# A change to a kernel

A Trainium2 kernel in raw Bass. Each change is traced through the code before it is run; then its result is given, and at the end why.

## The inputs

From the reference program:

~~~python
D_MODEL = 1024
BATCH = 1
SEQ = 256
DEPTH = 2
CHUNK = 64
N_MEM = 256
N_BRANCH = 5
BRANCH_WIDTH = D_MODEL // 2
N_HEADS = 4
HEAD_DIM = BRANCH_WIDTH // N_HEADS
SB_BLOCK = 128
GMLP_BLOCK = 128
GM_GROUPS = 4
CONV_WIDTH = 4
ROPE_BASE = 10000.0
EPS = 1e-6
_first_inputs = first_inputs
_narrow_inputs = first_inputs
XA_HEADS = 4
XA_HD = D_MODEL // XA_HEADS
W_A = D_MODEL
H_A = 8
HD_A = W_A // H_A
CONV_A = 4
C_RG = 8.0
W_B = D_MODEL // 2
POOL_WINDOWS = (2, 4, 8, 16)
G_B = len(POOL_WINDOWS)
HD_B = W_B // G_B
IN_AB = 2 * W_A + W_B
OUT_AB = W_A + W_B
CONV_C = 31
D_FF = 3 * D_MODEL
CONV_F = 3
N_EVEN = (DEPTH + 1) // 2
N_ODD = DEPTH // 2
_drawn_inputs = setup_inputs
def setup_inputs(seed=0):
    out = dict(first_inputs(seed))
    for name, value in second_inputs(seed + 1).items():
        if name != "x":
            out[name + "_2"] = value
    return out
def setup_inputs(seed=0):
    import zlib
    import numpy as np
    out = dict(_drawn_inputs(seed))
    spreads = {}
    factors = {'ab_norm_2': 6.898,
     'a_conv_b_2': 4.79,
     'a_gate_x_b_2': 8.0,
     'a_gate_a_b_2': 8.0,
     'b_group_b_2': 8.0,
     'c_norm_2': 25.709,
     'c_b_pw1_2': 47.451,
     'c_dw_b_2': 36.162,
     'c_ln_g_2': 33.012,
     'c_ln_b_2': 64.0,
     'c_b_pw2_2': 52.904,
     'xa_norm_2': 8.0,
     'xa_mem_norm_2': 8.0,
     'f_norm_2': 4.029,
     'f_dw_b_2': 8.0,
     'final_norm_2': 7.738}
    for name, (base, spread) in spreads.items():
        noise = np.random.default_rng([zlib.crc32(name.encode()), seed]).standard_normal(out[name].shape)
        drawn = base * np.exp(spread * noise) if base else spread * noise
        out[name] = jnp.asarray(drawn.astype(out[name].dtype))
    for name, factor in factors.items():
        out[name] = (out[name] * factor).astype(out[name].dtype)
    return out
~~~

## The kernel

This version passes the check below. Parts that the changes do not touch are left out, as marked.

~~~python
import concourse.bass as bass
import numpy as np
from concourse import mybir
from contextlib import ExitStack
F32 = mybir.dt.float32
F32R = mybir.dt.float32r
I32 = mybir.dt.int32
ACT = mybir.ActivationFunctionType
ALU = mybir.AluOpType
AX = mybir.AxisListType
P = 128
S, D = 256, 1024
NT, KD = S // P, D // P
# ... lines 14 to 20 left out
BANKS = 8
# ... lines 22 to 40 left out
    for at, inner, valid, other in ((C_LKM, -1.0, 0.0, -1.0), (C_NB, 0.0, -BIG, 0.0)):
# ... lines 42 to 48 left out
        at = C_DEC + 2 * P * h
# ... lines 50 to 75 left out
    def at(self, name, stage=None):
        return self.known[stage or self.stage, name] if self.known else 1
    def split_at(self, name, stage=None):
        return self.known["split", stage or self.stage, name] if self.known else 0
    def unit_at(self, name, stage=None):
        return self.known["unit", stage or self.stage, name] if self.known else 0
    def has(self, name, stage):
        return self.known is not None and (stage, name) in self.known
def build(nc, A, out, known):
    kn = known or [None] * 4
    now = [None]
    PC, SC, VC, GC = (Count(kn[i], now) for i in range(4))
    ctx = ExitStack()
    with ctx:
# ... lines 90 to 94 left out
        h_hi = sb("h_hi", [P, KD, S], F32R)
        h_lo = sb("h_lo", [P, KD, S], F32R)
# ... lines 97 to 121 left out
        st = sb("statistics", [P, 16, 8])
# ... lines 123 to 126 left out
        pe_done, act_done, vec_done, pool_done = (sem(n) for n in ("pe_done", "act_done", "vec_done", "pool_done"))
# ... lines 128 to 138 left out
        def feat(i, n=1):
            return sec(i, n).rearrange("p (j s) -> p j s", s=S)
# ... lines 141 to 144 left out
        def con(at, n=P):
# ... lines 146 to 152 left out
        H_HL = (h_hi, h_lo)
        M_HL = {"L0": (featr(17, 2), featr(19, 2)), "L1": (featr(13, 2), featr(15, 2)),
                "X": (featr(4, 2), featr(6, 2))}
        Y_HL = [(featr(18), featr(23)), (featr(0), featr(1))]
        YB_HL = (featr(13), featr(14))
        F_HL = [(featr(8), featr(10)), (featr(9), featr(11))]
# ... lines 159 to 172 left out
        for l in range(DEPTH):
            ORDER[f"L{l}"] = ((pick("cols", 0) if l == 0 else two("mk")) + four("hT") + (pick("cols", 1) if l == 0 else []) + two("sbq", "sbk") + pick("mlif", 0)
# ... lines 175 to 179 left out
                              + GATES(1) + two("xay") + GATES(2) + GATES(3) + two("yT4") + four("gate4", "up4") + pick("mgT", 0, 1) + pick("o", 0, 1) + pick("mgT", 2, 3) + pick("o", 2, 3))
            ORDER[f"X{l}"] = (pick("v", 2, 3) + four("hT", "q") + pick("s", 0, 1) + pick("p", 0, 1) + pick("s", 2, 3) + pick("oT", 0, 1)
                              + pick("p", 2, 3) + pick("o", 0, 1) + pick("oT", 2, 3) + pick("o", 2, 3))
            ORDER[f"F{l}"] = ((pick("k", 0, 1) if l == 0 else []) + four("hT", "o")
                              + [g for j in range(6) for g in two(f"g{j}", f"u{j}")])
        ORDER["AB"] = (pick("k", 0, 1) + four("hT") + two("pu") + four("rec") + pick("k", 2, 3) + two("pl")
                       + four("ga", "gx", "gate") + pick("v", 0, 1) + four("o"))
        ORDER["C"] = (pick("k", 2, 3) + four("hT") + pick("cb", 0) + pick("ca", 0) + pick("y", 0) + pick("cb", 1) + pick("ca", 1)
                      + pick("cb", 2) + pick("ca", 2) + pick("y", 1) + pick("cb", 3) + pick("ca", 3) + pick("cv", *CONV_PE)
# ... lines 189 to 191 left out
        last, touched, held = {}, [0] * BANKS, set()
        for stage in ("L0", "L1", "AB", "X0", "F0", "C", "X1", "F1"):
            for name, i in ORDER[stage]:
                if name in HELD:
                    b = PLACE[stage, HELD[name], i]
                    held.discard(b)
# ... lines 198 to 204 stand in the diff
                        held.add(b)
                    if (stage, name, i) == ("C", "v", 0):
                        held -= {PLACE[stage, "y", 0], PLACE[stage, "y", 1]}
                    if (stage[0], name, i) == ("X", "oT", 1):
                        held -= {PLACE[stage, "v", 2], PLACE[stage, "v", 3]}
                PLACE[stage, name, i] = b
                last[b] = (stage, name, i)
# ... lines 212 to 217 stand in the diff
            return b[:, :].rearrange("p (j s) -> p j s", j=2)
        def quarters(b):
# ... lines 220 to 315 left out
        def splitter(C, emit):
# ... lines 317 to 325 left out
            def past(name, i, more, stage=None):
                if known:
                    up_to(PC.split_at((name, i), stage) + more)
# ... lines 329 to 331 left out
        def _(sp):
# ... lines 333 to 335 left out
            for n, (split, src) in enumerate(UNITS):
# ... lines 337 to 342 left out
                dst = raw[:, r, 0:k * m].rearrange("p (k m) -> p k m", k=k)
                if m < 64:
                    with nc.allow_non_contiguous_dma(reason="eight gate columns"):
                        sp.dma_start(dst, src).then_inc(raw_full[r], 16)
                else:
                    sp.dma_start(dst, src).then_inc(raw_full[r], 16)
            sp.wait_ge(vec_done, VC.at("final0", "end"))
            sp.dma_start(out[0][0:P, :], rows_of(0)[:, 0, :]).then_inc(out_done, 16)
            sp.wait_ge(act_done, SC.at("half", "end"))
# ... lines 352 to 356 left out
        def _(pool):
# ... lines 358 to 409 left out
            pool.wait_ge(pe_done, PC.at(("cols", 0), "L0"))
            for dst, src in todo:
                pool.dma_start(dst, src).then_inc(rows2_in, 16)
            assert len(todo) * 16 == ROWS2
            for l in range(DEPTH):
                GC.enter(f"L{l}")
                if l:
                    pool.wait_ge(pe_done, PC.at(("up4", 3), "L0"))
                    pool.dma_start(arena[:, 17:19, :], A["mem_2"][0].rearrange("(t p) d -> p t d", p=P)).then_inc(mem2_in, 16)
                    pool.wait_ge(vec_done, VC.at("res", "L0"))
                    layer_rows(1)
                pool.wait_ge(act_done, SC.at("mlz"))
                nc.gpsimd.tensor_tensor(sec(10), sec(10), sec(9), ALU.mult).then_inc(pool_done, GC("mloz"))
            pool.wait_ge(pe_done, PC.at(("up4", 3), "L1"))
            pool.dma_start(sec(17), A["windows"]).then_inc(win_in, 16)
            pool.wait_ge(vec_done, VC.at("res", "L1"))
# ... lines 426 to 433 left out
            GC.enter("C")
            pool.wait_ge(pe_done, PC.at(("oT", 3), "X0"))
            diagonals(5, range(31))
            diagonals(7, range(16))
            pool.wait_ge(pe_done, PC.at(("o", 3), "F0"))
            diagonals(6, range(31))
            pool.wait_ge(pe_done, PC.at(("hT", 3)))
            diagonals(7, range(16, KEPT))
            ft = CONV_POOL
            pool.wait_ge(act_done, SC.at(f"tap{ft}"))
            yp = feat(16, 2)[:, ft, :]
            tap = junk[:, 0:S]
            for d in range(1, 31):
# ... lines 447 to 450 left out
                nc.gpsimd.tensor_tensor(yp[:, d:S], yp[:, d:S], tap[:, d:S], ALU.add)\
# ... lines 452 to 458 stand in the diff
        def _(act):
            def link(ins, *names):
                ins.then_inc(act_done, SC(*names))
                act.wait_ge(act_done, SC.n)
# ... lines 463 to 471 left out
            up_to, for_tile, past = splitter(SC, emit)
            def filled(name, i=0, more=None):
                if more is None:
                    for_tile(name, i)
                else:
                    past(name, i, more)
                act.wait_ge(pe_done, PC.at((name, i)))
                return bank(SC, name, i)
# ... lines 480 to 509 left out
            def next_norm(prev):
                log_exp_table()
                for n, t in pieces(prev):
                    if (n, t) == (1, 1):
                        past("o", 3, 2, prev)
                    act.wait_ge(vec_done, after_vec(f"res{n}{t}", prev))
                    square(xs[:, t, n * 512:(n + 1) * 512], "h", t, n)
                    if n:
# ... lines 518 to 528 stand in the diff
                         f"n_hi{k}")
            def rms(name, n):
# ... lines 531 to 533 left out
            def layer(l):
                SC.enter(f"L{l}")
# ... lines 536 to 761 left out
            for n in range(2):
                act.wait_ge(vec_done, after_vec(f"ya{n}"))
# ... lines 764 to 798 left out
            def ffn(l):
# ... lines 800 to 809 left out
                for j in range(6):
                    c = feat(j % 2)
                    if j >= 2:
                        act.wait_ge(vec_done, after_vec(f"h{j - 2}lo"))
# ... lines 814 to 874 left out
            act.wait_ge(vec_done, after_vec("gained", "F1"))
# ... lines 876 to 878 left out
        def _(dve):
            def link(ins, *names):
                ins.then_inc(vec_done, VC(*names))
                dve.wait_ge(vec_done, VC.n)
            tt, ts, stt = nc.vector.tensor_tensor, nc.vector.tensor_scalar, nc.vector.scalar_tensor_tensor
# ... lines 884 to 892 left out
            up_to, for_tile, past = splitter(VC, emit)
            def filled(name, i=0, more=None):
                if more is None:
                    for_tile(name, i)
                else:
                    past(name, i, more)
                dve.wait_ge(pe_done, PC.at((name, i)))
                return bank(VC, name, i)
            def after_act(name, stage=None):
                up_to(SC.split_at(name, stage))
                return SC.at(name, stage)
            def base(name, t, stage=None):
                dve.wait_ge(act_done, after_act(f"{name}.ss0{t}", stage))
                link(ts(st[:, 9, t:t + 1], st[:, 8, 2 * t:2 * t + 1], 1.0 / D, EPS, ALU.mult, ALU.add), f"{'next' if stage else name}.base{t}")
# ... lines 907 to 913 stand in the diff
                        base(name, t)
# ... lines 915 to 924 stand in the diff
                for k in range(KD):
                    dve.wait_ge(act_done, after_act(f"n_hi{k}"))
                    link(stt(dst[1][:, k, :], memT[:, k, :], c[:, col + k:col + k + 1], dst[0][:, k, :].bitcast(F32),
                             ALU.mult, ALU.subtract), *([f"n_lo{k // 2}"] if k % 2 else []))
            def low_of_bank(name, i, hi, lo, waits, *marks):
                b = halves(filled(name, i))
                dve.wait_ge(act_done, after_act(waits))
                link(tt(lo, b, hi.bitcast(F32), ALU.subtract), ("free", name, i), *marks)
            xn = rows_of(22)
            cosv, sinv = (trig[:, a].unsqueeze(2).to_broadcast([P, NT, H, 64]) for a in range(2))
            def angles():
# ... lines 936 to 940 left out
                for t in range(NT):
                    link(ts(ang[:, t, :], con(C_INV, 64), pos_f[:, t:t + 1], None, ALU.mult))
# ... lines 943 to 969 left out
            def layer(l):
# ... lines 971 to 1002 left out
                if l == 0:
                    hi, lo = M_HL["L0"]
                    for i in range(4):
                        b = halves(filled("memT", i))
                        for j in range(2):
                            k = 2 * i + j
                            dve.wait_ge(act_done, after_act(f"m_hi{k | 1}"))
# ... lines 1010 to 1059 left out
                dve.wait_ge(act_done, after_act("trig", "L0"))
# ... lines 1061 to 1116 left out
                for h in range(H):
                    b = halves(filled("xas", h))
                    link(nc.vector.tensor_reduce(st[:, 4, 2 * h:2 * h + 2], b, AX.X, ALU.max))
                    link(ts(st[:, 4, 2 * h:2 * h + 2], st[:, 4, 2 * h:2 * h + 2], -HD ** -0.5, None, ALU.mult), f"xamax{h}")
# ... lines 1121 to 1125 left out
                def y_low(b):
                    hi, lo = Y_HL[b % 2]
                    for i in range(2):
                        low_of_bank(f"yT{b}", i, hi[:, 2 * i:2 * i + 2, :], lo[:, 2 * i:2 * i + 2, :], f"yT{b}hi{i}", f"yT{b}lo{i}")
                def mg_low(*at):
                    for i in at:
                        low_of_bank("mgT", i, h_hi[:, 2 * i:2 * i + 2, :], h_lo[:, 2 * i:2 * i + 2, :], f"mgT{i}", f"mg_lo{i}")
                def merge(b, tiles=(0, 1, 2, 3)):
                    g = rows_of(8 if b % 2 == 0 else 19)
# ... lines 1135 to 1141 stand in the diff
                            link(tt(mv, u[:, :], gv, ALU.mult), ("free", f"up{b}", i), *marks)
                        else:
                            link(tt(gv, u[:, :], gv, ALU.mult), ("free", f"up{b}", i))
# ... lines 1145 to 1157 left out
                if l == 0:
                    mem_low(M_HL["L1"], 52 + 8, cols)
# ... lines 1160 to 1192 left out
            dve.wait_ge(act_done, after_act("pu"))
            dve.wait_ge(win_in, 16)
            src = feat(12)
            for d in range(4):
                w = 2 ** d
                dst = feat(13 + d % 2)
                link(tt(dst[:, d:4, w:S], src[:, d:4, w:S], src[:, d:4, 0:S - w], ALU.add))
                link(nc.vector.tensor_copy(dst[:, d:4, 0:w], src[:, d:4, 0:w]))
                rc = sec(17)[:, d * S:(d + 1) * S]
                link(tt(feat(16)[:, d, :], dst[:, d, :], rc, ALU.mult))
                link(tt(feat(16)[:, d, :], feat(16)[:, d, :], feat(12)[:, d, :], ALU.subtract), *(["pm"] if d == 3 else []))
                src = dst
# ... lines 1205 to 1214 left out
            for i in range(2):
                b = halves(filled("pl", i))
                for j in range(2):
                    g = 2 * i + j
# ... lines 1219 to 1225 stand in the diff
                link(tt(sec(8 + n), sec(8 + n), sec(2 + n), ALU.mult))
            for n in range(2):
                dve.wait_ge(act_done, after_act(f"a{n}"))
# ... lines 1229 to 1240 stand in the diff
                dve.wait_ge(act_done, after_act(f"ya{n}hi"))
                link(tt(h_lo[:, 4 * n:4 * n + 4, :], feat(10 + n), h_hi[:, 4 * n:4 * n + 4, :].bitcast(F32), ALU.subtract), f"ya{n}lo")
            residual("X0")
            def cross(l):
                VC.enter(f"X{l}")
                whole_norm(xs, xn, "h", "xn", based=True)
                low_part(COL_F[l], cols2)
                pr = sec(2, 2)
                def top(h):
                    b = halves(filled("s", h))
                    link(nc.vector.tensor_reduce(st[:, 4, 2 * h:2 * h + 2], b, AX.X, ALU.max))
                    link(ts(st[:, 4, 2 * h:2 * h + 2], st[:, 4, 2 * h:2 * h + 2], -1.0 / 16, None, ALU.mult), f"max{h}")
                def divide(h):
                    dve.wait_ge(act_done, after_act(f"e{h}"))
                    link(nc.vector.reciprocal(st[:, 5, 2 * h:2 * h + 2], st[:, 5, 2 * h:2 * h + 2]))
                    for t in range(NT):
                        v = pr[:, h * 512 + t * S:h * 512 + (t + 1) * S]
                        link(ts(v, v, st[:, 5, 2 * h + t:2 * h + t + 1], None, ALU.mult), *([f"pn{h}"] if t else []))
# ... lines 1259 to 1268 left out
            def ffn(l):
# ... lines 1270 to 1273 left out
                for j in range(6):
                    c = feat(j % 2)
                    for i in range(2):
                        b = halves(filled(f"g{j}", i))
                        for q in range(2):
                            f, ft = 2 * i + q, 4 * j + 2 * i + q
                            dve.wait_ge(act_done, after_act(f"tap{ft | 1}"))
                            for d in range(1, 3):
                                cc = w0 + 24 * (2 - d) + ft
                                last = d == 2 and q == 1
# ... lines 1284 to 1290 left out
                    dve.wait_ge(act_done, after_act(f"h{j}hi"))
# ... lines 1292 to 1298 left out
            def glu(i):
                b = halves(filled("ca", i))
                dve.wait_ge(act_done, after_act(f"cb{i}"))
# ... lines 1302 to 1307 left out
            def taps(i, between):
                acc = halves(bank(VC, "y", i))
                dve.wait_ge(act_done, after_act(f"tap{CONV_DVE[i][1]}"))
                for d in range(1, 31):
                    between(d)
                    for j, ft in enumerate(CONV_DVE[i]):
                        c = w0 + 8 * (30 - d) + ft
                        dst = y[:, ft, d:S] if d == 30 else acc[:, j, d:S]
# ... lines 1316 to 1343 left out
            row = sec(22)[:, 0:S]
            link(ts(row, b[:, 0:S], 1.0 / D, None, ALU.mult), ("free", "mu", 0))
            bc = row.unsqueeze(1).to_broadcast([P, 2, S])
            dve.wait_ge(act_done, after_act(f"cv{SHARED}"))
            dve.wait_ge(pool_done, GC.at(f"dw{CONV_POOL}"))
            for u in range(4):
                at = slice(2 * u, 2 * u + 2)
                link(tt(feat(8, 2)[:, at, :], y[:, at, :], bc, ALU.subtract), f"cen{u}")
            b = filled("var", 0)
            link(ts(row, b[:, 0:S], 1.0 / D, EPS, ALU.mult, ALU.add), ("free", "var", 0), "var")
            dve.wait_ge(act_done, after_act("rstd"))
            for u in range(4):
                at = slice(2 * u, 2 * u + 2)
                link(tt(feat(8, 2)[:, at, :], feat(8, 2)[:, at, :], bc, ALU.mult), f"xhat{u}")
# ... lines 1358 to 1364 stand in the diff
            cross(1)
            ffn(1)
# ... lines 1367 to 1372 left out
        def _(pe):
            mm = nc.tensor.matmul
            at = [0]
            ALL = (0, 1, 2, 3)
            def begin(name, i=0):
                before = BEFORE[PC.stage, name, i]
                if before is not None:
                    stage, *tile = before
                    key = ("free", *tile)
                    if SC.has(key, stage):
                        pe.wait_ge(act_done, SC.at(key, stage))
# ... lines 1384 to 1405 left out
                unit(KD, 2 * H)
                return [x.rearrange("p (k m) -> p k m", k=KD) for x in (w_hi[:, NTH[n] % SPLIT, 0:W], w_lo[:, n % RAW, W:2 * W])]
# ... lines 1408 to 1446 stand in the diff
                    for t in range(NT):
                        ins = nc.tensor.transpose(b[:, j, t * P:(t + 1) * P], src[:, t, (2 * i + j) * P:(2 * i + j + 1) * P], ident)
                end(ins, name, i)
# ... lines 1450 to 1457 stand in the diff
                        if t:
                            end(ins, "hT", i)
            def scores(name, h, q, k):
                b = begin(name, h)
                mm(b[:, 0:S], k[:, h, 0:P], q[:, h, :], start=True, stop=True)
                end(mm(b[:, S:TRI], k[:, h, P:S], q[:, h, P:S], start=False, stop=True, skip_group_check=True), name, h)
            def mix(name, t, w, v):
                b = begin(name, t)
                for h in range(H):
                    o = h * TRI
                    y = b[:, h * HD:(h + 1) * HD]
                    if t == 0:
                        ins = mm(y, w[:, o:o + P], v[:, 0, h * HD:(h + 1) * HD], start=True, stop=True)
                    else:
                        mm(y, w[:, o + P:o + S], v[:, 0, h * HD:(h + 1) * HD], start=True, stop=False)
                        ins = mm(y, w[:, o + S:o + TRI], v[:, 1, h * HD:(h + 1) * HD], start=False, stop=True)
                end(ins, name, t)
            def layer(l):
# ... lines 1476 to 1481 left out
                else:
                    pe.wait_ge(vec_done, VC.at("n_lo3", "L0"))
                    proj_F("mk", src=M_HL["L1"], us=(0, 1, 2), last=False)
                norm_T()
                if l == 0:
                    pe.wait_ge(rows_in, 10 * 16)
                    b = begin("cols", 1)
# ... lines 1489 to 1495 stand in the diff
                for k in range(KD):
                    for n, (wp, sp_) in enumerate(passes(w, H_HL)):
                        ins = mm(b[0:32 + H, 0:S], wp[:, k, 0:32 + H], sp_[:, k, :],
                                 start=k == 0 and n == 0, stop=k == KD - 1 and n == 2)
                used(ins, ("mlif", 0))
                proj_T("sbv")
# ... lines 1502 to 1505 left out
                proj_T("sbz")
                if l:
                    proj_T("mv", src=M_HL["L1"])
                pe.wait_ge(act_done, SC.at("sbk1"))
                for h in range(H):
                    scores("sbs", h, feat(0), feat(1))
                proj_F("mlq")
                proj_F("mlk")
                sbr = sec(13, 2)
                for h in range(H):
# ... lines 1516 to 1518 left out
                    mm(b[:, 0:S], con(C_TRI), e[:, 0:S], start=False, stop=False, skip_group_check=True)
                    mm(b[:, P:S], ones, e[:, S:TRI], start=False, stop=False, skip_group_check=True)
# ... lines 1521 to 1527 stand in the diff
                    for t in range(NT):
# ... lines 1529 to 1532 left out
                for h in range(H):
                    b = begin("mld", h)
                    sel = ident_r[0:H, h:h + 1].to_broadcast([H, P])
                    for n in range(2):
                        mm(b[:, 0:S], sel, gr_hl[:, n, :], start=n == 0, stop=False, skip_group_check=True)
                        mm(b[:, S:TRI], sel, gr_hl[:, n, P:S], start=False, stop=False, skip_group_check=True)
                    diagonals = b[:, :].rearrange("p (c s) -> p c s", c=2)[:, :, 0:P]
                    end(mm(diagonals, ident_r[:, :], mask_r.unsqueeze(1).to_broadcast([P, 2, P]), start=False, stop=True,
                           skip_group_check=True), "mld", h)
                pe.wait_ge(act_done, SC.at("sbw3"))
                for t in range(NT):
                    mix("sby", t, sbr, tok(2))
                proj_T("mlo")
                proj_T("mlz")
# ... lines 1547 to 1555 left out
                pe.wait_ge(act_done, SC.at("mlk"))
# ... lines 1557 to 1582 left out
                pe.wait_ge(act_done, SC.at("rkT1"))
# ... lines 1584 to 1594 left out
                proj_T("xaz")
                pe.wait_ge(vec_done, VC.at("gmln"))
                pe.wait_ge(vec_done, VC.at("wsT"))
                for t in range(NT):
                    b = quarters(begin("gmy", t))
                    for g in range(4):
                        ins = mm(b[:, g, :], wsT[:, g, :], tok4(20)[:, t, g, :], start=True, stop=True)
                    end(ins, "gmy", t)
                pe.wait_ge(act_done, SC.at("xaq1"))
                for h in range(H):
                    b = halves(begin("xas", h))
                    for t in range(NT):
                        ins = mm(b[:, t, :], feat(2)[:, h, t * P:(t + 1) * P], feat(4)[:, h, :], start=True, stop=True)
                    end(ins, "xas", h)
                YS = [3, 10, 21, 7, 17]
                def gates(b_, ready):
                    pe.wait_ge(vec_done, VC.at(ready))
                    for i in range(2):
# ... lines 1613 to 1624 stand in the diff
                    pe.wait_ge(act_done, SC.at(f"xae{h}"))
                    b = halves(begin("xap", h))
# ... lines 1627 to 1632 left out
                pe.wait_ge(act_done, SC.at("xap3"))
                for t in range(NT):
                    b = begin("xay", t)
                    for h in range(H):
                        for m in range(2):
                            o = h * 512 + m * S + t * P
                            ins = mm(b[:, h * HD:(h + 1) * HD], sec(13, 2)[:, o:o + P], tok(5)[:, m, h * HD:(h + 1) * HD],
                                     start=m == 0, stop=m == 1)
                    end(ins, "xay", t)
                gates(2, "gmy")
# ... lines 1643 to 1659 stand in the diff
            pe.wait_ge(vec_done, VC.at("n_lo3", "L1"))
# ... lines 1661 to 1667 stand in the diff
            w = unit(4, P)
            pe.wait_ge(vec_done, VC.at("pm"))
            for i in range(2):
                b = halves(begin("pl", i))
                for j in range(2):
                    ins = mm(b[:, j, :], w[:, 2 * i + j, :], feat(16)[:, 2 * i + j, :], start=True, stop=True)
                if i == 0:
                    end(ins, "pl", i)
            used(ins, ("pl", 1))
            for name in ("ga", "gx"):
                w = unit(8, P)
                for i in range(4):
                    pe.wait_ge(vec_done, VC.at(f"xr{i}"))
                    b = halves(begin(name, i))
                    for j in range(2):
                        ins = mm(b[:, j, :], w[:, 2 * i + j, :], feat(2, 2)[:, 2 * i + j, :], start=True, stop=True)
                    if i < 3:
                        end(ins, name, i)
                used(ins, (name, 3))
# ... lines 1687 to 1698 stand in the diff
                norm_T()
                proj_T("v", 2, src=M_HL["X"], us=(2,), first=False, last=False)
                q, k = feat(0, 2), feat(18 if l == 0 else 12, 2)
                v = rows_of(20 if l == 0 else 14)
                def logits(h):
                    b = halves(begin("s", h))
                    for t in range(NT):
                        for d in range(2):
                            ins = mm(b[:, t, :], q[:, 2 * h + d, t * P:(t + 1) * P], k[:, 2 * h + d, :], start=d == 0, stop=d == 1)
# ... lines 1708 to 1716 left out
                def values(h):
                    pe.wait_ge(act_done, SC.at(f"pT{h}"))
                    b = halves(begin("oT", h))
                    for d in range(2):
                        for m in range(2):
                            c = h * 256 + d * P
# ... lines 1723 to 1750 stand in the diff
                    pe.wait_ge(vec_done, VC.at("n_lo3", "X0"))
                    proj_F("k", 0, src=M_HL["X"], us=(0, 1), last=False)
                norm_T()
                if l == 0:
# ... lines 1755 to 1763 stand in the diff
                down(5)
            cross(0)
            ffn(0)
            PC.enter("C")
# ... lines 1768 to 1785 stand in the diff
                for k in tiles:
                    if not mean:
                        mean.append(begin("mu", 0))
                    if k in CONV_PE:
                        pe.wait_ge(act_done, SC.at(f"cv{k}"))
# ... lines 1791 to 1793 left out
                        pe.wait_ge(vec_done, VC.at(f"dw{k}"))
                    ins = mm(mean[0][:, 0:S], ones, feat(16, 2)[:, k, :], start=k == 0, stop=k == SHARED)
# ... lines 1796 to 1802 stand in the diff
                pe.wait_ge(pool_done, GC.at("diag716" if ft == SHARED else f"diag{ft}0"))
                pe.wait_ge(vec_done, VC.at(f"glu{ft}"))
                b = begin("cv", ft)
                for d in range(taps):
                    ins = mm(b[:, d:S], diag(ft, d), feat(2, 2)[:, ft, 0:S - d], start=d == 0, stop=d == taps - 1,
                             skip_group_check=True)
# ... lines 1809 to 1812 left out
            proj_T("v", 0, src=M_HL["X"], us=(0, 1), last=False)
            b = begin("var", 0)
            for k in range(KD):
                pe.wait_ge(act_done, SC.at(f"sq{k // 2}"))
                ins = mm(b[:, 0:S], ones, feat(10, 2)[:, k, :], start=k == 0, stop=k == KD - 1)
# ... lines 1818 to 1824 stand in the diff
    return [C.marks for C in (PC, SC, VC, GC)]
COL_AB, COL_C, COL_F = 0, 80, (376, 496)
# ... lines 1827 to 1841 left out
    known, before = None, ()
    while known != before:
        before = known
# ... lines 1845 to 1852 left out
~~~

## The check

Each version is built for the chip and then run in the instruction-level simulator with its race detector on. The run must end, and the outputs must be finite and agree with the reference within bounds. A version can fail by a data race, a semaphore race, a deadlock, NaN or inf, wrong values, a read of memory that it has not written, or a refusal by the build. The simulator fills memory that was never written with NaN and refuses most reads of bytes that still belong to an earlier tile.

## Change 1, to the kernel above

~~~diff
--- before.py
+++ after.py
@@ -198,7 +198,7 @@
                 else:
                     own = range(BANKS)
                     if stage[0] == "F":
-                        own = [4 + i] if name in ("o", "k") or (stage, name) == ("F1", "hT") else range(4)
+                        own = range(BANKS) if name == "k" or (stage, name) == ("F0", "hT") else [4 + i] if name in ("o", "hT") else range(4)
                     b = min((b for b in own if b not in held), key=lambda b: touched[b])
                     BEFORE[stage, name, i] = last.get(b)
                     if name in HELD.values() or (stage[0] == "X" and name == "v") or (stage, name) == ("C", "y"):
@@ -212,6 +212,8 @@
                 touched[b] = len(PLACE)
         def pieces(prev):
             return [(n, t) for t in range(NT) for n in range(2)] if prev[0] == "L" else [(n, t) for n in range(2) for t in range(NT)]
+        def ahead(C):
+            return 2 + {"L1": 1, "AB": 1, "X0": 1, "X1": 1, "F0": 2, "C": 2}.get(C.stage, 0)
         def bank(C, name, i=0):
             return ps[PLACE[C.stage, name, i]]
         def halves(b):
@@ -452,7 +454,7 @@
                     .then_inc(pool_done, GC(*([f"dw{ft}"] if d == 30 else [])))
                 pool.wait_ge(pool_done, GC.n)
             pool.wait_ge(brow_in, 8 * 16)
-            pool.wait_ge(vec_done, VC.at("xn1"))
+            pool.wait_ge(vec_done, VC.at("xn11"))
             for t in range(NT):
                 nc.gpsimd.tensor_tensor(xs[:, t, :], xs[:, t, :], brow[:, 0:D], ALU.add).then_inc(pool_done, GC(f"bias{t}"))
         @block.scalar
@@ -518,11 +520,11 @@
                         root("h", t, prev)
             def gains(col, c):
                 for i in range(4):
-                    b = halves(filled("hT", i, 2))
+                    b = halves(filled("hT", i, ahead(SC)))
                     for j in range(2):
                         k = 2 * i + j
                         link(nc.scalar.activation(h_hi[:, k, :], b[:, j, :], ACT.Copy, scale=c[:, col + k:col + k + 1]),
-                             *(["hT%d" % i] if j else []))
+                             f"h_hi{k}")
             def mem_gains(dst, col, c):
                 for k in range(KD):
                     link(nc.scalar.activation(dst[0][:, k, :], memT[:, k, :], ACT.Copy, scale=c[:, col + k:col + k + 1]),
@@ -907,7 +909,12 @@
             def normalise(src, dst, name, mark):
                 for t in range(NT):
                     dve.wait_ge(act_done, after_act(f"{name}.rstd{t}"))
-                    link(ts(dst[:, t, :], src[:, t, :], st[:, 1, t:t + 1], None, ALU.mult), f"{mark}{t}")
+                    if t and mark == "xn":
+                        for n in range(2):
+                            at = slice(n * 512, (n + 1) * 512)
+                            link(ts(dst[:, t, at], src[:, t, at], st[:, 1, t:t + 1], None, ALU.mult), f"xn1{n}")
+                    else:
+                        link(ts(dst[:, t, :], src[:, t, :], st[:, 1, t:t + 1], None, ALU.mult), f"{mark}{t}")
             def whole_norm(src, dst, name, mark, based=False):
                 if not based:
                     for t in range(NT):
@@ -915,10 +922,10 @@
                 normalise(src, dst, name, mark)
             def low_part(col, c):
                 for i in range(4):
-                    b = halves(filled("hT", i, 2))
-                    dve.wait_ge(act_done, after_act("hT%d" % i))
+                    b = halves(filled("hT", i, ahead(VC)))
                     for j in range(2):
                         k = 2 * i + j
+                        dve.wait_ge(act_done, after_act(f"h_hi{k}"))
                         link(stt(h_lo[:, k, :], b[:, j, :], c[:, col + k:col + k + 1], h_hi[:, k, :].bitcast(F32),
                                  ALU.mult, ALU.subtract), *([("free", "hT", i), "h_lo%d" % i] if j else []))
             def mem_low(dst, col, c):
@@ -1135,7 +1142,7 @@
                     for i in tiles:
                         n, t = divmod(i, 2)
                         dve.wait_ge(act_done, after_act(f"gate{b}{i}"))
-                        u = filled(f"up{b}", i)
+                        u = filled(f"up{b}", i, 2 if b == 4 and i < 2 else None)
                         gv, mv = g[:, t, n * 512:(n + 1) * 512], mg[:, t, n * 512:(n + 1) * 512]
                         marks = [f"merge{b}{n}"] if t else []
                         if b == 0:
@@ -1219,7 +1226,7 @@
                     link(ts(feat(12)[:, g, :], b[:, j, :], cols2[:, COL_AB + 72 + g:COL_AB + 73 + g],
                             cols2[:, COL_AB + 76 + g:COL_AB + 77 + g], ALU.add, ALU.mult),
                          *([("free", "pl", i)] if j else []))
-            link(nc.vector.tensor_copy(YB_HL[0], feat(12)))
+            link(nc.vector.tensor_copy(YB_HL[0], feat(12)), "yb_hi")
             link(tt(YB_HL[1], feat(12), YB_HL[0].bitcast(F32), ALU.subtract), "yb_lo")
             dve.wait_ge(act_done, after_act("gx3"))
             for n in range(2):
@@ -1229,12 +1236,14 @@
                 link(tt(sec(2 + n), sec(16 + n), sec(16 + n), ALU.mult))
                 link(stt(sec(10 + n), sec(2 + n), 1.0, sec(10 + n), ALU.add, ALU.mult), f"mult2{n}")
             for n in range(2):
+                if n:
+                    past("v", 1, 2)
                 dve.wait_ge(act_done, after_act(f"mult{n}"))
                 link(tt(sec(8 + n), sec(8 + n), sec(10 + n), ALU.mult))
                 for k in range(4 * n, 4 * n + 4):
                     link(nc.vector.tensor_tensor_scan(feat(10, 2)[:, k, :], feat(16, 2)[:, k, :], feat(8, 2)[:, k, :], 0.0,
                                                       ALU.mult, ALU.add))
-                past("v", 1, 2 + n)
+                past("v", 1, 1 + 2 * n)
                 dve.wait_ge(act_done, after_act(f"gate{n}"))
                 link(tt(sec(10 + n), sec(10 + n), sec(n), ALU.mult), f"ya{n}")
             for n in range(2):
@@ -1358,7 +1367,7 @@
             for u in range(4):
                 at = slice(2 * u, 2 * u + 2)
                 dve.wait_ge(act_done, after_act(f"silu{u}"))
-                link(nc.vector.tensor_copy(h_hi[:, at, :], feat(10, 2)[:, at, :]))
+                link(nc.vector.tensor_copy(h_hi[:, at, :], feat(10, 2)[:, at, :]), f"c_hi{u}")
                 link(tt(h_lo[:, at, :], feat(10, 2)[:, at, :], h_hi[:, at, :].bitcast(F32), ALU.subtract), f"c_lo{u}")
             dve.wait_ge(pool_done, GC.at("bias1"))
             residual("X1")
@@ -1408,39 +1417,62 @@
             def used(ins, *names):
                 ins.then_inc(pe_done, PC(*names))
                 PC.marks["unit", at[0] - 1] = PC.n
+            def features_hi(k):
+                return SC.at(f"h_hi{k}")
+            def features_lo(u):
+                return VC.at("h_lo%d" % u)
+            NORMED = dict(hi=(act_done, features_hi), lo=features_lo)
             def passes(w, src):
                 return (w[0], src[0]), (w[1], src[0]), (w[0], src[1])
-            def proj_T(name, i0=0, src=H_HL, us=ALL, first=True, last=True, ready=None):
+            def proj_T(name, i0=0, src=H_HL, us=ALL, first=True, last=True, hi=None, lo=None):
                 bs = [begin(name, i0 + t) if first else bank(PC, name, i0 + t) for t in range(NT)]
+                def row(u, kk, t, n, wp, sp_):
+                    return mm(bs[t][:, :], sp_[:, 2 * u + kk, t * P:(t + 1) * P], wp[:, kk, :],
+                              start=first and u == us[0] and kk == 0 and n == 0,
+                              stop=last and u == us[-1] and kk == 1 and n == 2)
                 for u in us:
                     w = unit(2, W)
-                    if ready:
-                        pe.wait_ge(vec_done, VC.at(ready % u if "%" in ready else ready))
+                    ends = last and u == us[-1]
+                    if lo:
+                        for kk in range(2):
+                            pe.wait_ge(hi[0], hi[1](2 * u + kk))
+                            for t in range(NT):
+                                for n in range(2):
+                                    row(u, kk, t, n, w[n], src[0])
+                        pe.wait_ge(vec_done, lo(u))
                     for t in range(NT):
                         for kk in range(2):
                             for n, (wp, sp_) in enumerate(passes(w, src)):
-                                ins = mm(bs[t][:, :], sp_[:, 2 * u + kk, t * P:(t + 1) * P], wp[:, kk, :],
-                                         start=first and u == us[0] and kk == 0 and n == 0,
-                                         stop=last and u == us[-1] and kk == 1 and n == 2)
-                        if last and u == us[-1] and t == 0:
+                                if n == 2 or not lo:
+                                    ins = row(u, kk, t, n, wp, sp_)
+                        if ends and t == 0:
                             end(ins, name, i0)
-                    used(ins, *([(name, i0 + 1)] if last and u == us[-1] else []))
-            def proj_F(name, i0=0, src=H_HL, us=ALL, first=True, last=True, ready=None):
+                    used(ins, *([(name, i0 + 1)] if ends else []))
+            def proj_F(name, i0=0, src=H_HL, us=ALL, first=True, last=True, hi=None, lo=None):
                 bs = [halves(begin(name, i0 + i) if first else bank(PC, name, i0 + i)) for i in range(2)]
+                def tile(u, kk, f, n, wp, sp_):
+                    i, j = divmod(f, 2)
+                    return mm(bs[i][:, j, :], wp[:, kk, f * P:(f + 1) * P], sp_[:, 2 * u + kk, :],
+                              start=first and u == us[0] and kk == 0 and n == 0 and j == 0,
+                              stop=last and u == us[-1] and kk == 1 and n == 2, skip_group_check=True)
                 for u in us:
                     w = unit(2, W)
-                    if ready:
-                        pe.wait_ge(vec_done, VC.at(ready % u))
+                    ends = last and u == us[-1]
+                    if lo:
+                        for kk in range(2):
+                            pe.wait_ge(hi[0], hi[1](2 * u + kk))
+                            for f in range(4):
+                                for n in range(2):
+                                    tile(u, kk, f, n, w[n], src[0])
+                        pe.wait_ge(vec_done, lo(u))
                     for f in range(4):
-                        i, j = divmod(f, 2)
                         for kk in range(2):
                             for n, (wp, sp_) in enumerate(passes(w, src)):
-                                ins = mm(bs[i][:, j, :], wp[:, kk, f * P:(f + 1) * P], sp_[:, 2 * u + kk, :],
-                                         start=first and u == us[0] and kk == 0 and n == 0 and j == 0,
-                                         stop=last and u == us[-1] and kk == 1 and n == 2, skip_group_check=True)
-                        if last and u == us[-1] and f == 1:
+                                if n == 2 or not lo:
+                                    ins = tile(u, kk, f, n, wp, sp_)
+                        if ends and f == 1:
                             end(ins, name, i0)
-                    used(ins, *([(name, i0 + 1)] if last and u == us[-1] else []))
+                    used(ins, *([(name, i0 + 1)] if ends else []))
             def turn(name, i, src):
                 b = halves(begin(name, i))
                 for j in range(2):
@@ -1450,8 +1482,9 @@
             def norm_T():
                 bs = [halves(begin("hT", i)) for i in range(4)]
                 for t in range(NT):
-                    pe.wait_ge(vec_done, VC.at(f"xn{t}"))
                     for i in range(4):
+                        if i in (0, 2 * t):
+                            pe.wait_ge(vec_done, VC.at(f"xn1{i // 2}" if t else "xn0"))
                         for j in range(2):
                             k = 2 * i + j
                             ins = nc.tensor.transpose(bs[i][:, j, t * P:(t + 1) * P], rows_of(22)[:, t, k * P:(k + 1) * P], ident)
@@ -1489,7 +1522,7 @@
                     end(nc.tensor.transpose(b[:, 0:104], rows[0:104, :], ident[0:104, 0:104]), "cols", 1)
                 else:
                     proj_F("mk", src=M_HL["L1"], us=(3,), first=False)
-                proj_F("sbq", ready="h_lo%d")
+                proj_F("sbq", **NORMED)
                 proj_F("sbk")
                 w = gate_unit()
                 b = begin("mlif")
@@ -1521,7 +1554,7 @@
                     end(mm(b[:, S:TRI], con(C_TRI), e[:, S:TRI], start=False, stop=True, skip_group_check=True), "sbw", h)
                 proj_T("mlv")
                 if l == 0:
-                    proj_F("mk", src=M_HL["L0"], ready="m_lo%d")
+                    proj_F("mk", src=M_HL["L0"], hi=(act_done, lambda k: SC.at(f"m_hi{k}")), lo=lambda u: VC.at(f"m_lo{u}"))
                 pe.wait_ge(vec_done, VC.at("mlrows"))
                 b = begin("mle")
                 for n, r in enumerate((3, 2)):
@@ -1613,12 +1646,12 @@
                         turn(f"yT{b_}", i, tok(YS[b_]))
                     for n in range(2):
                         proj_T(f"gate{b_}", 2 * n)
-                    up = f"yT{b_}lo%d"
+                    up = dict(hi=(act_done, lambda k: SC.at(f"yT{b_}hi{k // 2}")), lo=lambda u: VC.at(f"yT{b_}lo{u}"))
                     if b_ < 4:
                         for n in range(2):
-                            proj_T(f"up{b_}", 2 * n, src=Y_HL[b_ % 2], us=(0, 1), ready=up)
+                            proj_T(f"up{b_}", 2 * n, src=Y_HL[b_ % 2], us=(0, 1), **up)
                         return
-                    proj_T("up4", 0, src=Y_HL[0], us=(0, 1), ready=up)
+                    proj_T("up4", 0, src=Y_HL[0], us=(0, 1), **up)
                     proj_T("up4", 2, src=Y_HL[0], us=(0,), last=False)
                 gates(0, "y01")
                 for h in range(H):
@@ -1643,17 +1676,18 @@
                 gates(3, "rt.y")
                 gates(4, "y41")
                 merged = rows_of(11)
+                MERGED = dict(hi=(act_done, lambda k: SC.at(f"mgT{k // 2}")), lo=lambda u: VC.at(f"mg_lo{u}"))
                 pe.wait_ge(vec_done, VC.at("merge40"))
                 for i in range(2):
                     turn("mgT", i, merged)
                 proj_T("up4", 2, src=Y_HL[0], us=(1,), first=False)
-                proj_T("o", 0, us=(0, 1), last=False, ready="mg_lo%d")
+                proj_T("o", 0, us=(0, 1), last=False, **MERGED)
                 pe.wait_ge(vec_done, VC.at("merge41"))
                 for i in range(2, 4):
                     turn("mgT", i, merged)
-                proj_T("o", 2, us=(0, 1), last=False, ready="mg_lo%d")
+                proj_T("o", 2, us=(0, 1), last=False, **MERGED)
                 for n in range(2):
-                    proj_T("o", 2 * n, us=(2, 3), first=False, ready="mg_lo%d")
+                    proj_T("o", 2 * n, us=(2, 3), first=False, **MERGED)
             layer(0)
             layer(1)
             PC.enter("AB")
@@ -1661,7 +1695,7 @@
             proj_F("k", 0, src=M_HL["X"], us=(0, 1, 2), last=False)
             norm_T()
             proj_F("k", 0, src=M_HL["X"], us=(3,), first=False)
-            proj_F("pu", ready="h_lo%d")
+            proj_F("pu", **NORMED)
             proj_F("rec", 0)
             proj_F("rec", 2)
             proj_F("k", 2, src=M_HL["X"])
@@ -1687,12 +1721,13 @@
             proj_F("gate", 0)
             proj_F("gate", 2)
             proj_T("v", 0, src=M_HL["X"])
+            SCANNED = dict(hi=(act_done, lambda k: SC.at(f"ya{k // 4}hi")), lo=lambda u: VC.at(f"ya{u // 2}lo"))
             for n in range(2):
-                proj_T("o", 2 * n, src=YB_HL, us=(0, 1), last=False, ready="yb_lo")
+                proj_T("o", 2 * n, src=YB_HL, us=(0, 1), last=False, hi=(vec_done, lambda k: VC.at("yb_hi")), lo=lambda u: VC.at("yb_lo"))
             for n in range(2):
-                proj_T("o", 2 * n, us=(0, 1), first=False, last=False, ready="ya0lo")
+                proj_T("o", 2 * n, us=(0, 1), first=False, last=False, **SCANNED)
             for n in range(2):
-                proj_T("o", 2 * n, us=(2, 3), first=False, ready="ya1lo")
+                proj_T("o", 2 * n, us=(2, 3), first=False, **SCANNED)
             def cross(l):
                 PC.enter(f"X{l}")
                 proj_T("v", 2, src=M_HL["X"], us=(0, 1), last=False)
@@ -1723,28 +1758,29 @@
                             ins = mm(b[:, d, :], v[:, m, c:c + P], sec(8, 2)[:, h * 512 + m * S:h * 512 + (m + 1) * S],
                                      start=m == 0, stop=m == 1)
                     end(ins, "oT", h)
-                proj_F("q", 0, ready="h_lo%d")
+                proj_F("q", 0, **NORMED)
                 proj_F("q", 2, us=(0, 1), last=False)
                 pe.wait_ge(act_done, SC.at("q1"))
                 logits(0)
                 logits(1)
                 proj_F("q", 2, us=(2, 3), first=False)
-                pe.wait_ge(act_done, SC.at("q3"))
                 proj_T("v", 2, src=M_HL["X"], us=(3,), first=False)
                 p_T(0)
                 p_T(1)
+                pe.wait_ge(act_done, SC.at("q3"))
                 logits(2)
                 logits(3)
                 values(0)
                 values(1)
                 p_T(2)
                 p_T(3)
-                proj_T("o", 0, us=(0, 1), last=False, ready="o_lo%d")
+                MIXED = dict(hi=(act_done, lambda k: SC.at(f"oT{k // 2}hi")), lo=lambda u: VC.at(f"o_lo{u}"))
+                proj_T("o", 0, us=(0, 1), last=False, **MIXED)
                 values(2)
                 values(3)
                 proj_T("o", 2, us=(0, 1), last=False)
                 for n in range(2):
-                    proj_T("o", 2 * n, us=(2, 3), first=False, ready="o_lo%d")
+                    proj_T("o", 2 * n, us=(2, 3), first=False, **MIXED)
             def ffn(l):
                 PC.enter(f"F{l}")
                 if l == 0:
@@ -1755,9 +1791,10 @@
                     proj_F("k", 0, src=M_HL["X"], us=(2, 3), first=False)
                 def down(j):
                     for n in range(2):
-                        proj_T("o", 2 * n, src=F_HL[j % 2], us=(0, 1), first=j == 0, last=j == 5, ready=f"h{j}lo")
+                        proj_T("o", 2 * n, src=F_HL[j % 2], us=(0, 1), first=j == 0, last=j == 5,
+                               hi=(act_done, lambda k: SC.at(f"h{j}hi")), lo=lambda u: VC.at(f"h{j}lo"))
                 for j in range(6):
-                    proj_F(f"g{j}", ready=None if j else "h_lo%d")
+                    proj_F(f"g{j}", **({} if j else NORMED))
                     proj_F(f"u{j}")
                     if j:
                         down(j - 1)
@@ -1768,18 +1805,27 @@
             proj_F("k", 2, src=M_HL["X"], us=(0, 1), last=False)
             norm_T()
             proj_F("k", 2, src=M_HL["X"], us=(2, 3), first=False)
-            def proj_Q(name, q, ready=None):
+            def proj_Q(name, q, staged=False):
                 b = halves(begin(name, q))
+                def tile(u, kk, j, n, wp, sp_):
+                    return mm(b[:, j, :], wp[:, kk, j * P:(j + 1) * P], sp_[:, 4 * u + kk, :],
+                              start=u == 0 and kk == 0 and n == 0 and j == 0, stop=u == 1 and kk == 3 and n == 2,
+                              skip_group_check=True)
                 for u in range(2):
                     w = unit(4, S)
+                    if staged:
+                        for kk in range(4):
+                            pe.wait_ge(act_done, features_hi(4 * u + kk))
+                            for j in range(2):
+                                for n in range(2):
+                                    tile(u, kk, j, n, w[n], h_hi)
                     for j in range(2):
                         for kk in range(4):
-                            if ready and j == 0 and kk % 2 == 0:
-                                pe.wait_ge(vec_done, VC.at(ready % (2 * u + kk // 2)))
+                            if staged and j == 0 and kk % 2 == 0:
+                                pe.wait_ge(vec_done, features_lo(2 * u + kk // 2))
                             for n, (wp, sp_) in enumerate(passes(w, H_HL)):
-                                ins = mm(b[:, j, :], wp[:, kk, j * P:(j + 1) * P], sp_[:, 4 * u + kk, :],
-                                         start=u == 0 and kk == 0 and n == 0 and j == 0, stop=u == 1 and kk == 3 and n == 2,
-                                         skip_group_check=True)
+                                if n == 2 or not staged:
+                                    ins = tile(u, kk, j, n, wp, sp_)
                     used(ins, *([(name, q)] if u else []))
             mean = []
             def mu(*tiles):
@@ -1796,7 +1842,7 @@
                     if k == SHARED:
                         end(ins, "mu", 0)
             for q in range(4):
-                proj_Q("cb", q, ready=None if q else "h_lo%d")
+                proj_Q("cb", q, staged=q == 0)
                 proj_Q("ca", q)
             for ft in CONV_PE:
                 taps = KEPT if ft == SHARED else 31
@@ -1818,7 +1864,7 @@
             end(ins, "var", 0)
             proj_T("v", 0, src=M_HL["X"], us=(2, 3), first=False)
             for n in range(2):
-                proj_T("o", 2 * n, ready="c_lo%d")
+                proj_T("o", 2 * n, hi=(vec_done, lambda k: VC.at(f"c_hi{k // 2}")), lo=lambda u: VC.at(f"c_lo{u}"))
             cross(1)
             ffn(1)
             assert at[0] == len(UNITS)
~~~

### Trace

1. Diff in order.
- PLACE: stage-F banks for `k` and F0 `hT` become all eight.
- `ahead(C)`: 3 units in L1, AB, X0, X1; 4 in F0, C; 2 otherwise.
- Pool: waits `xn11` instead of `xn1`.
- `gains`: each activation marks `h_hi{k}`; the `hT{i}` mark goes.
- `normalise`: tile 1 of `xn` splits into `xn10`, `xn11`.
- `low_part`: wait on `hT{i}` becomes a wait on `h_hi{k}` inside the j loop.
- `merge`, AB scan: split counts move.
- New marks `yb_hi`, `c_hi{u}`.
- PE: `proj_T`, `proj_F`, `proj_Q` issue the passes over the high part first, then wait for the low part.
- `norm_T`: waits per half of tile 1. `cross`: the `q3` wait moves later.

2. PLACE. Is a bank list empty anywhere? F0 orders k0, k1, then four hT, then four o. If k is not held, hT takes the least recently touched banks, and o takes [4+i]. Formerly k also sat at 4+i ahead of o at 4+i, so k did not block those banks then. `BEFORE[stage, name, i] = last.get(b)` records whichever tile held the bank, and `begin` waits on its free mark. The contents of HELD are left out; the printed part shows no clash.

3. Names of `xn`. `normalise` with mark "xn" gives xn0 at t=0 and xn10, xn11 at t=1. `norm_T` at t=0 waits at i=0 only, since `(0, 2 * t)` is (0, 0): `xn0`. At t=1 it waits at i=0 for xn10 and at i=2 for xn11. i=0,1 read columns 0..511 (k=0..3), which xn10 covers; i=2,3 read 512..1023, covered by xn11. The Pool adds the bias to xs after xn11, the last read of xs by `normalise`. These reads are covered.

4. Accumulation flags. `proj_T` staged, u=0: kk=0, t=0, n=0 starts bank bs[0]; t=1, n=0 starts bs[1]; n=1 adds. kk=1 has start False. Then n=2 for kk=0,1 adds and stops at the last unit. Each bank starts once. `proj_F`: kk=0: f=0 (i=0, j=0) starts bank 0, f=1 (j=1) writes cleared columns of the same bank without start, f=2 starts bank 1, f=3 fills its other half. The Trainium skill's PSUM page states that a first matmul clears the whole bank's bits and a later one without the flag overwrites where the bit is clear, so the second half is right. `proj_Q`: u=0, kk=0, j=0, n=0 starts; j=1 follows. In every staged form the three products of each kk are issued once: two early and n=2 late.

5. High-part names. `yT{b}hi{i}`, `mgT{i}`, `h{j}hi`, `ya{n}hi` are awaited through `after_act` by printed Vector lines, so Scalar writes them. `yb_hi` and `c_hi{u}` are marked in the diff, with `c_hi{k // 2}` covering the two-section copy `at`. `m_hi{k}` for even k: the printed Vector line uses only `m_hi{k | 1}`; the Scalar line that marks it is left out. `oT{h}hi` is left out too. No finding is taken from these.

6. `low_part` and `gains`. Does the new wait leave the two engines apart on the bank? For i=0, both take the same bank: `b = halves(filled("hT", i, ahead(SC)))` on Scalar and `b = halves(filled("hT", i, ahead(VC)))` on Vector, 2 KiB per partition, j=0 at columns 0..255 and j=1 at 256..511. Scalar: activation k=0 reads `b[:, 0, :]`, increments act_done with mark h_hi0, `link` waits for that value, then activation k=1 reads `b[:, 1, :]` with mark h_hi1.
Vector: `dve.wait_ge(act_done, after_act(f"h_hi{k}"))` with k=0 passes at exactly the increment that releases Scalar's k=1. Its `stt` reads `b[:, 0, :]`.
So Scalar reading columns 256..511 and Vector reading columns 0..255 of one bank, in all four quadrants, have no order between them. Scalar's k=1 waits only on act_done; Vector's k=0 waits only for h_hi0.

7. Is it harmless because both read, or the columns are disjoint? The skill's PSUM page states the opposite: Scalar-read with Vector-read in one bank and quadrant raises a collision whether the bytes are the same or disjoint, and readers mostly get wrong data. The old line waited for `hT%d`, marked at j=1, so Scalar had finished both halves first. The kernel's other readers of a shared bank keep that care: `m_hi{k | 1}` before the memT bank, `tap{ft | 1}` before the g bank, `CONV_DVE[i][1]` before y. Here k=0 and not `k | 1` is used. The middle trip is the same: i=2, h_hi4 releases Vector onto half 0 while Scalar reads half 1 for k=5. At j=1 Vector waits for h_hi{2i+1}, after which Scalar is on the next bank. So the collision is once per bank, four per norm, starting in stage L0.

8. Could a lag on Vector close it? `after_act` may emit weight splits first, and `filled` may put splits before the wait, so on a given run Vector can arrive late. That is timing and not an order; no semaphore covers the pair. With Vector idle at the wait, both start within a semaphore delay of each other.

9. Remaining places. `cross`: `q3` still precedes logits(2), and v unit 3 and `p_T(0)` do not appear to read q 2,3; p_T's body is left out. AB: `past("v", 1, 1 + 2 * n)` gives 1 then 3, with 2 before the second scan, so the final count matches the old 3. `ahead`: 3 in AB covers one k unit and two pu units; 4 in C covers two k and the next two. The ring sizes RAW and SPLIT are left out, so a cycle cannot be shown. `merge`: up4 tiles 0 and 1 now split 2 units ahead, which are the two single-unit up4 calls around the mgT turns.

10. Weighing. Arithmetic, flags and printed names hold. The one fault shown by printed lines is the unordered pair on each hT bank, first in L0: Scalar's read of half 1 against Vector's read of half 0. It comes before any output value is compared. The forecast is a PSUM bank conflict reported as a race, with the only doubt whether the detector counts two reads.

Verdict before the run: it fails with a data race (chance of passing: 14 in 100).

### Result

The version failed with a data race.

~~~text
PsumBankConflict: PSUM bank conflict (core 0): Activation READ(bank1) and the earlier DVE READ(bank1) both use PSUM bank 1, partitions 0-31, and nothing orders them: the earlier instruction is DVE instruction #8 and engine Activation is only synchronized with DVE instructions through #4.
Prior Instruction I-5113 : DVE TensorScalarPtr wait:S[act_done]>=10 out=[dt.float32r@h_lo_set:[[2048, 128], [1, 256]]] in=[dt.float32@bank1_set:[[512, 128], [1, 256]], dt.float32@vector_columns_set:[[104, 128], [1, 1]], dt.float32@h_hi_set:[[2048, 128], [1, 256]]] op0=AluOpType.mult reverse0=False op1=AluOpType.subtract reverse1=False apply_transpose=False is_tensor_scalar_addr=False is_scalar_tensor_tensor=True is_tensor_tensor_scan=False negate_second_output=False  update:S[vec_done]++1
Current Instruction I-1496 : ACT Activation wait:S[act_done]>=10 out=[dt.float32r@h_hi_set+256:[[2048, 128], [1, 256]]] in=[dt.float32@bank1_set+256:[[512, 128], [1, 256]], 0, dt.float32@vector_columns_set+1:[[104, 128], [1, 1]], 0] func=ActivationFunctionType.Copy  update:S[act_done]++1
~~~

## Trying a fix

Step 6 found it. I-5113, the `stt` for k=0, and I-1496, the activation for k=1 (`bank1_set+256`), both wait for act_done>=10 and read bank1. A repair must hold Vector until Scalar has left both halves: wait for `h_hi{k | 1}`.

~~~diff
--- before.py
+++ after.py
@@ -926,5 +926,5 @@
                     for j in range(2):
                         k = 2 * i + j
-                        dve.wait_ge(act_done, after_act(f"h_hi{k}"))
+                        dve.wait_ge(act_done, after_act(f"h_hi{k | 1}"))
                         link(stt(h_lo[:, k, :], b[:, j, :], c[:, col + k:col + k + 1], h_hi[:, k, :].bitcast(F32),
                                  ALU.mult, ALU.subtract), *([("free", "hT", i), "h_lo%d" % i] if j else []))
~~~

Vector now starts on an hT bank only after Scalar's second activation on it has finished, the order the old `hT%d` mark gave. TensorE still waits per `h_hi{k}`, so the early high passes stay. Scalar never waits for `h_lo` within `gains`, so the later wait closes no printed cycle. What remains is a fault that this one hid, in the split counts of `ahead` or the moved waits, whose ring sizes are left out; passing is likely. Chance of passing: 85 in 100.

The patched version passed the check.

The run confirms that waiting for `h_hi{k | 1}` cures the fault: Vector reads a bank after both Scalar reads of it. Given up is the overlap of Vector's first half with Scalar's second; TensorE's early high passes stay. The "must" before the run was too strong: making Scalar's second read wait for Vector's first would also order the pair. The forecast's "never waits for `h_lo`" holds for the printed lines of `gains`; `splitter` is partly left out. The patched version was not run on a chip.

## Why change 1 failed

Accesses by two engines to one PSUM bank and quadrant must be ordered, reads against reads and disjoint columns included. The rule comes from the message and from the Trainium skill's PSUM page. Before the change the `hT%d` mark, set after Scalar's second half, protected these lines.

A chip would be harmed when the reads overlap: the page reports a `PSUM_COLLISION` error, status 1004, and mostly wrong data for colliding readers.

The trace in hindsight. The forecast before the first run was right, by the true cause; steps 6 and 7 decided it. The result settles step 10's doubt: the checker counts two reads. Steps 2, 5 and 9 left HELD, the `m_hi` and `oT` marks, p_T's body and the ring sizes open because those lines are left out; the patched version keeps that code and passed.

To carry over. When a wait between two engines that use one PSUM bank is moved from the end of the bank to a part of it, check that each access of the other engine to that bank and quadrant is still ordered before or after, not only those to the columns about to be accessed.
